# A change to a kernel

A Trainium2 kernel in Tile. Each change is traced through the code before it is run; then its result is given, and at the end why.

## The inputs

From the reference program:

~~~python
D_MODEL = 1024
BATCH = 1
SEQ = 2048
DEPTH = 1
CHUNK = 64
D_MIX = 2 * D_MODEL
SSD_WIDTH = D_MIX // 2
SSD_HEAD_DIM = 64
SSD_HEADS = SSD_WIDTH // SSD_HEAD_DIM
SSD_GROUPS = 2
SSD_STATE = 128
SSD_CONV = 4
SSD_XBC = SSD_WIDTH + 2 * SSD_GROUPS * SSD_STATE
ML_WIDTH = D_MIX - SSD_WIDTH
ML_HEADS = 8
ML_HEAD_DIM = ML_WIDTH // ML_HEADS
ML_CONV = 4
IN_COLS = (SSD_WIDTH + SSD_XBC + SSD_HEADS) + (4 * ML_WIDTH + 2 * ML_HEADS)
MOE_GROUPS = 4
EXPERTS_PER_GROUP = 8
N_EXPERTS = MOE_GROUPS * EXPERTS_PER_GROUP
TOP_K = 2
D_EXPERT = D_MODEL // 2
EPS = 1e-6
STAB_INIT = -1e30
kernel_name = "hybrid_ssd_mlstm_hiermoe_block"
_drawn_inputs = setup_inputs
def setup_inputs(seed: int = 0) -> dict:
    key = jax.random.key(seed)
    ks = jax.random.split(key, 26)
    nrm = lambda k, s, sc: jax.random.normal(k, s, jnp.float32) * sc
    dt0 = jnp.exp(jax.random.uniform(ks[6], (DEPTH, SSD_HEADS), jnp.float32, math.log(1e-3), math.log(1e-1)))
    return {
        "x": jax.random.normal(ks[0], (BATCH, SEQ, D_MODEL), jnp.float32),
        "norm1_w": 1.0 + nrm(ks[1], (DEPTH, D_MODEL), 0.02),
        "w_in": nrm(ks[2], (DEPTH, D_MODEL, IN_COLS), D_MODEL ** -0.5),
        "ssd_conv_w": nrm(ks[3], (DEPTH, SSD_CONV, SSD_XBC), SSD_CONV ** -0.5),
        "ssd_conv_b": nrm(ks[4], (DEPTH, SSD_XBC), 0.02),
        "ssd_dt_bias": dt0 + jnp.log(-jnp.expm1(-dt0)),
        "ssd_a_log": jnp.log(jax.random.uniform(ks[5], (DEPTH, SSD_HEADS), jnp.float32, 1.0, 16.0)),
        "ssd_d": 1.0 + nrm(ks[7], (DEPTH, SSD_HEADS), 0.1),
        "ssd_norm_w": 1.0 + nrm(ks[8], (DEPTH, SSD_WIDTH), 0.02),
        "ml_conv_w": nrm(ks[9], (DEPTH, ML_CONV, 2 * ML_WIDTH), ML_CONV ** -0.5),
        "ml_conv_b": nrm(ks[10], (DEPTH, 2 * ML_WIDTH), 0.02),
        "ml_i_bias": nrm(ks[11], (DEPTH, ML_HEADS), 0.1),
        "ml_f_bias": 3.0 + 3.0 * jax.random.uniform(ks[12], (DEPTH, ML_HEADS), jnp.float32),
        "ml_norm_w": 1.0 + nrm(ks[13], (DEPTH, ML_WIDTH), 0.02),
        "w_out": nrm(ks[14], (DEPTH, D_MIX, D_MODEL), D_MIX ** -0.5),
        "norm2_w": 1.0 + nrm(ks[15], (DEPTH, D_MODEL), 0.02),
        "router_g_w": nrm(ks[16], (DEPTH, D_MODEL, MOE_GROUPS), D_MODEL ** -0.5),
        "router_g_b": nrm(ks[17], (DEPTH, MOE_GROUPS), 0.01),
        "router_e_w": nrm(ks[18], (DEPTH, D_MODEL, N_EXPERTS), D_MODEL ** -0.5),
        "router_e_b": nrm(ks[19], (DEPTH, N_EXPERTS), 0.01),
        "exp_w_gate": nrm(ks[20], (DEPTH, N_EXPERTS, D_MODEL, D_EXPERT), D_MODEL ** -0.5),
        "exp_w_up": nrm(ks[21], (DEPTH, N_EXPERTS, D_MODEL, D_EXPERT), D_MODEL ** -0.5),
        "exp_w_down": nrm(ks[22], (DEPTH, N_EXPERTS, D_EXPERT, D_MODEL), D_EXPERT ** -0.5),
        "norm_f_w": 1.0 + nrm(ks[23], (D_MODEL,), 0.02),
    }
def setup_inputs(seed=0):
    import zlib
    import numpy as np
    out = dict(_drawn_inputs(seed))
    spreads = {}
    factors = {'ssd_norm_w': 10.332,
     'ml_conv_b': 4.011,
     'ml_i_bias': 64.0,
     'ml_norm_w': 16.059,
     'router_g_b': 28.155,
     'router_e_b': 19.045,
     'norm_f_w': 8.469,
     'norm2_w': 4.923}
    for name, (base, spread) in spreads.items():
        noise = np.random.default_rng([zlib.crc32(name.encode()), seed]).standard_normal(out[name].shape)
        drawn = base * np.exp(spread * noise) if base else spread * noise
        out[name] = __import__('jax').numpy.asarray(drawn.astype(out[name].dtype))
    for name, factor in factors.items():
        out[name] = (out[name] * factor).astype(out[name].dtype)
    return out
~~~

## The kernel

This version passes the check below. Parts that the changes do not touch are left out, as marked.

~~~python
from contextlib import ExitStack
import concourse.bass as bass
import concourse.tile as tile
from concourse import mybir
from concourse._compat import with_exitstack
F32 = mybir.dt.float32
F32R = mybir.dt.float32r
I32 = mybir.dt.int32
U32 = mybir.dt.uint32
AF = mybir.ActivationFunctionType
OP = mybir.AluOpType
PSUM = bass.MemoryType.PSUM
DRAM = bass.MemoryType.DRAM
D = 1024
S = 2048
T = 512
NB = S // T
L = 128
NC = T // L
KD = D // 128
SH = 16
MH = 8
NE = 32
NG = 4
FE = 512
EPS = 1e-6
NEG = -1e30
Z0, X0, B0, DT0, Q0, K0, V0, O0, I0 = 0, 1024, 2048, 2560, 2576, 3600, 4624, 5648, 6672
KSCALE = 128 ** -0.5
RAW, WK, AHEAD, XG = 4, 26, 4, 1
FIRST = 10
WB = 5
def bc(ap, shape):
    return ap.to_broadcast(shape)
@with_exitstack
def hybrid_block_kernel(ctx, tc, x, norm1_w, w_in, ssd_conv_w, ssd_conv_b, ssd_dt_bias, ssd_a_log,
                        ssd_d, ssd_norm_w, ml_conv_w, ml_conv_b, ml_i_bias, ml_f_bias, ml_norm_w,
                        w_out, norm2_w, router_g_w, router_g_b, router_e_w, router_e_b,
                        exp_w_gate, exp_w_up, exp_w_down, norm_f_w, out, nblk=NB, dbg=None):
    nc = tc.nc
    V, A, G, PE = nc.vector, nc.scalar, nc.gpsimd, nc.tensor
    dbg = dbg or {}
    consts = ctx.enter_context(tc.tile_pool(name="consts", bufs=1))
    dram = ctx.enter_context(tc.tile_pool(name="dram", bufs=1, space=DRAM))
    x1d = dram.tile([S, D], F32, name="x1d")
    rx, mx = ExitStack(), ExitStack()
    rt = rx.enter_context(tc.tile_pool(name="rt", bufs=1, side="right"))
    ps_s = ctx.enter_context(tc.tile_pool(name="ps_s", bufs=2, space=PSUM))
    ps_y = ctx.enter_context(tc.tile_pool(name="ps_y", bufs=2, space=PSUM))
    pers = mx.enter_context(tc.tile_pool(name="pers", bufs=1))
    hp = mx.enter_context(tc.tile_pool(name="hp", bufs=2))
    ring = mx.enter_context(tc.tile_pool(name="ring", bufs=5))
    blk = mx.enter_context(tc.tile_pool(name="blk", bufs=1))
    gcol = mx.enter_context(tc.tile_pool(name="gcol", bufs=2))
    wp = mx.enter_context(tc.tile_pool(name="wp", bufs=2))
    tmp = mx.enter_context(tc.tile_pool(name="tmp", bufs=2))
    ps_acc = mx.enter_context(tc.tile_pool(name="ps_acc", bufs=4, space=PSUM))
    def sc(shape, name):
        return ps_s.tile(shape, F32, name=name, tag="sc")
    def x_load(b):
        xt = []
        for i in range(4):
            if i % 2 == 0:
                xi = ring.tile([128, 2, D], F32, name="xi", tag="ring")
            nc.sync.dma_start(xi[:, i % 2, :], x[b * T + i * 128:b * T + i * 128 + 128, :])
            xt.append(xi[:, i % 2, :])
        return xt
    x0 = x_load(0)
    it = tmp.tile([128, 128], I32, name="it", tag="ta")
    G.iota(it, pattern=[[1, 128]], base=0, channel_multiplier=-1)
    ident = consts.tile([128, 128], F32, name="ident")
    V.tensor_scalar(ident, it, 0.0, None, op0=OP.is_equal)
    tri = consts.tile([128, 128], F32, name="tri")
    V.tensor_scalar(tri, it, 0.0, None, op0=OP.is_ge)
    neg = consts.tile([128, 128], F32, name="neg")
    V.tensor_scalar(neg, tri, 1.0, -NEG, op0=OP.subtract, op1=OP.mult)
    ones = consts.tile([128, 128], F32, name="ones")
    V.memset(ones, 1.0)
    selA = consts.tile([128, 24], F32R, name="selA")
    V.tensor_tensor(selA[:, 0:16], ident[:, 0:16], ident[:, 32:48], op=OP.add)
    V.tensor_tensor(selA[:, 16:24], ident[:, 64:72], ident[:, 96:104], op=OP.add)
    selB = consts.tile([64, 8], F32R, name="selB")
    V.tensor_tensor(selB, ident[0:64, 0:8], ident[0:64, 32:40], op=OP.add)
    tris = consts.tile([128, 128], F32, name="tris")
    V.tensor_scalar(tris, it, 0.0, None, op0=OP.is_gt)
    eio = consts.tile([128, NE], F32, name="eio")
    G.iota(eio, pattern=[[1, NE]], base=0, channel_multiplier=0, allow_small_or_imprecise_dtypes=True)
    gio = consts.tile([128, NE], F32, name="gio")
    G.iota(gio, pattern=[[1, NG], [0, NE // NG]], base=0, channel_multiplier=0,
           allow_small_or_imprecise_dtypes=True)
    tio = consts.tile([128, S // 128], F32, name="tio")
    G.iota(tio, pattern=[[128, S // 128]], base=0, channel_multiplier=1, allow_small_or_imprecise_dtypes=True)
    lst = dram.tile([NE * S, 8], I32, name="lst")
    ohs = consts.tile([128, NE], F32, name="ohs")
    V.memset(ohs, 0.0)
    cnt = consts.tile([1, NE + 1], I32, name="cnt")
    pcol = consts.tile([128, 172], F32, name="pcol")
    gb = consts.tile([128, 32], F32, name="gb")
    coef = consts.tile([128, 24], F32, name="coef")
    dco = consts.tile([128, SH], F32, name="dco")
    wg = consts.tile([128, KD, 64], F32R, name="wg")
    selg = consts.tile([64, 32], F32, name="selg")
    V.tensor_tensor(selg, ident[0:64, 0:32], ident[0:64, 32:64], op=OP.add)
    wr = consts.tile([128, KD, 36], F32, name="wr")
    rb = consts.tile([128, 36], F32, name="rb")
    CW_S, CW_M, CB_S, CB_M, N1, NS, NM, N2 = 0, 48, 112, 124, 140, 148, 156, 164
    if True:
        rows = tmp.tile([128, 2, 128], F32, name="rows", tag="th")
        V.memset(rows, 0.0)
        def prow(at, src, n):
            r, j = at % 124, at // 124
            G.dma_start(rows[r:r + n, j, :], src)
# ... lines 113 to 120 left out
        for j, w in ((0, 124), (1, 48)):
            pp = sc([128, 128], "pp")
            PE.transpose(pp[:, :w], rows[:w, j, :], ident[:w, :w])
            V.tensor_copy(pcol[:, j * 124:j * 124 + w], pp[:, :w])
        V.tensor_scalar(pcol[:, 0:N1], pcol[:, 0:N1], 0.5, None, op0=OP.mult)
        V.tensor_scalar(pcol[:, NM:NM + 8], pcol[:, NM:NM + 8], 0.5, None, op0=OP.mult)
        def brow(dst, src):
            nc.sync.dma_start(dst, src.to_broadcast([128, src.shape[1]]))
# ... lines 129 to 136 left out
        wgr = tmp.tile([128, KD, 32], F32, name="wgr", tag="cacc")
        w3 = w_in.rearrange("(k p) c -> p k c", p=128)
        nc.sync.dma_start(wgr[:, :, 0:16], w3[:, :, DT0:DT0 + 16])
        nc.sync.dma_start(wgr[:, :, 16:32], w3[:, :, I0:I0 + 16])
        for k in range(KD):
            n1 = pcol[:, N1 + k:N1 + k + 1]
            A.activation(wg[:, k, 0:32], wgr[:, k, :], AF.Copy, scale=n1)
# ... lines 144 to 148 left out
        nc.sync.dma_start(wr[:, :, 32:36], router_g_w.rearrange("(k p) c -> p k c", p=128))
        for k in range(KD):
            V.tensor_scalar(wr[:, k, :], wr[:, k, :], pcol[:, N2 + k:N2 + k + 1], None, op0=OP.mult)
    def rsqrt(pool, o, v, n):
        s = pool.tile([128, n], I32, name="rs_i", tag="rs_i", bufs=2)
        V.tensor_scalar(s, v.bitcast(I32), 1, None, op0=OP.arith_shift_right)
        V.tensor_scalar(s, s, -1.0, float(0x5F3759DF), op0=OP.mult, op1=OP.add)
        r = s.bitcast(F32)
        t = pool.tile([128, n], F32, name="rs_t", tag="rs_t", bufs=2)
        for i in range(3):
            V.tensor_tensor(t, r, r, op=OP.mult)
            V.scalar_tensor_tensor(t, t, -0.5, v, op0=OP.mult, op1=OP.mult)
            V.scalar_tensor_tensor(o, t, 1.5, r, op0=OP.add, op1=OP.mult)
            r = o
    hist = pers.tile([128, 28, 3], F32, name="hist")
    G.memset(hist, 0.0)
    st = pers.tile([128, 2, T], F32, name="st")
    G.memset(st, 0.0)
    cst = pers.tile([128, MH, 129], F32, name="cst")
    G.memset(cst, 0.0)
    mlast = pers.tile([8, 1], F32, name="mlast")
    V.memset(mlast, NEG)
    zro = tmp.tile([128, T], F32, name="zro", tag="th")
    V.memset(zro, 0.0)
    br1 = pers.tile([128, T], F32R, name="br1")
    V.tensor_copy(br1, zro)
    br2 = pers.tile([64, T], F32R, name="br2")
    V.tensor_copy(br2, zro[0:64])
    def split(hi, lo, src, w=None):
        if w is None:
            A.copy(hi, src)
            V.tensor_tensor(lo, src, hi.bitcast(F32), op=OP.subtract)
        else:
            A.activation(hi, src, AF.Copy, scale=w)
            V.scalar_tensor_tensor(lo, src, w, hi.bitcast(F32), op0=OP.mult, op1=OP.subtract)
    def wpieces(w, r0, nk, c0, scale=None):
        for kp in range(nk // 2):
            raw = wp.tile([128, 2, T], F32, name="raw", tag="raw")
            a = r0 + kp * 256
            nc.sync.dma_start(raw, w[a:a + 256, c0:c0 + T].rearrange("(k p) c -> p k c", p=128))
            for k in range(2):
                hi = wp.tile([128, T], F32R, name="whi", tag="whi", bufs=WB)
                lo = wp.tile([128, T], F32R, name="wlo", tag="wlo", bufs=WB)
                sw = None if scale is None else pcol[:, scale + 2 * kp + k:scale + 2 * kp + k + 1]
                split(hi, lo, raw[:, k, :], sw)
                yield 2 * kp + k, hi, lo
    def accs():
        return [ps_acc.tile([128, T], F32, name="acc", tag="acc") for _ in range(4)]
    def product(kind, w, r0, nk, c0, src, scale=None):
        acc = accs()
        ps = wpieces(w, r0, nk, c0, scale)
        for k0 in range(0, nk, 2):
            two = [next(ps), next(ps)]
            for i in range(4):
                s = slice(i * 128, i * 128 + 128)
                for k, whi, wlo in two:
                    shi, slo = src(k)
                    for n, (a, b) in enumerate(((shi, whi), (slo, whi), (shi, wlo))):
                        f = k == 0 and n == 0
                        e = k == nk - 1 and n == 2
                        if kind == "c":
                            PE.matmul(acc[i], b[:, s], a, start=f, stop=e)
                        else:
                            PE.matmul(acc[i], a[:, s], b, start=f, stop=e)
        return acc
    def conv(ps, ct, dest):
        n, cw, c, b = (12, CW_S, ct, CB_S + ct) if ct < 12 else (16, CW_M, ct - 12, CB_M + ct - 12)
        w = [pcol[:, cw + k * n + c:cw + k * n + c + 1] for k in range(4)]
        raw = tmp.tile([128, T + 3], F32, name="craw", tag="craw")
        G.tensor_copy(raw[:, 0:3], hist[:, ct, :])
        A.copy(raw[:, 3:], ps)
        h = G.tensor_copy(hist[:, ct, :], raw[:, T:T + 3])
        if todo:
            with tc.issue_after(h.ins):
                enlist(*todo.pop(0))
        a = tmp.tile([128, T], F32, name="cacc", tag="cacc")
        A.activation(a, ps, AF.Identity, bias=pcol[:, b:b + 1], scale=w[3])
        for k in range(3):
            V.scalar_tensor_tensor(a, raw[:, k:k + T], w[k], a, op0=OP.mult, op1=OP.add)
        t = tmp.tile([128, T], F32, name="cth", tag="th")
        A.activation(t, a, AF.Tanh)
        V.scalar_tensor_tensor(dest, t, 1.0, a, op0=OP.add, op1=OP.mult)
    def h_prep(xt):
        ssq = gcol.tile([128, 4, 2], F32, name="ssq")
        sst = gcol.tile([128, 4], F32, name="sst")
        rst = gcol.tile([128, 4], F32, name="rst")
        hs = [[hp.tile([128, 4, T], F32R, name=n, tag=n) for n in ("hh", "hl")] for q in range(2)]
        for i in range(4):
            junk = tmp.tile([128, T], F32, name="junk", tag="th")
            for n in range(2):
                A.activation(junk, xt[i][:, n * T:n * T + T], AF.Square, accum_out=ssq[:, i, n:n + 1])
        V.tensor_tensor(sst, ssq[:, :, 0], ssq[:, :, 1], op=OP.add)
        V.tensor_scalar(sst, sst, 1.0 / D, EPS, op0=OP.mult, op1=OP.add)
        rsqrt(gcol, rst, sst, 4)
        for i in range(4):
# ... lines 244 to 247 left out
            for q in range(2):
                tp = sc([128, 4, 128], "tp")
                for k in range(4):
                    kk = 4 * q + k
                    PE.transpose(tp[:, k, :], xt[i][:, kk * 128:kk * 128 + 128], ident)
                hh, hl = (a[:, :, i * 128:i * 128 + 128] for a in hs[q])
                split(hh, hl, tp)
        return [(hs[k // 4][0][:, k % 4, :], hs[k // 4][1][:, k % 4, :]) for k in range(KD)]
    def gates1(hs):
        gp = ps_y.tile([64, T], F32, name="gp", tag="py")
        for k in range(KD):
            for n in range(2):
                PE.matmul(gp, wg[:, k, :], hs[k][n], start=k + n == 0, stop=k + n == KD)
        gs = tmp.tile([64, T], F32, name="gs", tag="cacc")
        A.copy(gs, gp)
# ... lines 263 to 265 left out
        gg = gcol.tile([128, NC, 32], F32, name="gg")
        V.tensor_tensor(gg, gt, bc(gb[:, None, :], [128, NC, 32]), op=OP.add)
        sa = rt.tile([128, NC, 24], F32, name="sa")
        V.tensor_copy(sa[:, :, 0:16], gg[:, :, 0:16])
        V.tensor_scalar(sa[:, :, 16:24], gg[:, :, 24:32], -1.0, None, op0=OP.mult)
        sy = rt.tile([128, NC, 24], F32, name="sy")
        V.scalar_tensor_tensor(sy, sa, -1.0, sa, op0=OP.mult, op1=OP.max)
        A.activation(sy, sy, AF.Exp, scale=-1.0)
        sd = rt.tile([128, NC, 24], F32, name="sd")
        V.tensor_scalar(sd, sy, 2.0, None, op0=OP.add)
        V.reciprocal(sd, sd)
        V.tensor_tensor(sy, sy, sd, op=OP.mult)
        V.tensor_tensor(sd, sy, sy, op=OP.mult)
        sq = rt.tile([128, NC, 24], F32, name="sq")
        V.tensor_scalar(sq, sd, 1.0 / 17, None, op0=OP.mult)
        for d in (15, 13, 11, 9, 7, 5, 3):
            V.scalar_tensor_tensor(sq, sq, 1.0 / d, sd, op0=OP.add, op1=OP.mult)
        V.scalar_tensor_tensor(sq, sq, 1.0, sy, op0=OP.add, op1=OP.mult)
        V.tensor_scalar(sa, sa, 0.0, None, op0=OP.max)
        dt = gcol.tile([128, NC, 24], F32, name="dt")
        V.scalar_tensor_tensor(dt, sq, 2.0, sa, op0=OP.mult, op1=OP.add)
        ad = gcol.tile([128, NC, 24], F32, name="ad")
        V.tensor_tensor(ad, dt, bc(coef[:, None, :], [128, NC, 24]), op=OP.mult)
        return gg, dt, ad
    def gates2(gg, dt, ad):
        cp = sc([128, 2, NC * 24], "cp")
# ... lines 292 to 294 left out
        cs = gcol.tile([128, 2, NC, 24], F32, name="cs")
        V.tensor_copy(cs.rearrange("p t c h -> p t (c h)"), cp)
        cum, tot = cs[:, 0], cs[:, 1]
        eacs = gcol.tile([128, NC, SH], F32, name="eacs")
        A.activation(eacs, cum[:, :, 0:16], AF.Exp)
        etot = gcol.tile([128, NC, SH], F32, name="etot")
        A.activation(etot, tot[:, :, 0:16], AF.Exp)
        dec = gcol.tile([128, NC, SH], F32, name="dec")
        V.tensor_tensor(dec, tot[:, :, 0:16], cum[:, :, 0:16], op=OP.subtract)
        A.activation(dec, dec, AF.Exp)
        vs = gcol.tile([128, NC, MH], F32, name="vs")
        V.tensor_tensor(vs, gg[:, :, 16:24], cum[:, :, 16:24], op=OP.subtract)
        def to_rows(src, n, name):
            r = sc([n, T], name)
            for c in range(NC):
                PE.transpose(r[:, c * L:c * L + L], src[:, c, :], ident)
            return r
        def split_rows(dst, at, n, src):
            A.copy(dst[at:at + n], src)
            V.tensor_tensor(dst[at + 32:at + 32 + n], src, dst[at:at + n].bitcast(F32), op=OP.subtract)
        split_rows(br1, 0, 16, to_rows(cum[:, :, 0:16], 16, "ra"))
        lf = tmp.tile([8, T], F32, name="lf", tag="cacc")
        A.copy(lf, to_rows(ad[:, :, 16:24], 8, "rl"))
        mr = tmp.tile([8, T + 1], F32, name="mr", tag="craw")
# ... lines 319 to 321 left out
        ur = tmp.tile([8, T], F32, name="ur", tag="cacc")
        V.tensor_tensor(ur, to_rows(cum[:, :, 16:24], 8, "rf"), mr[:, 1:], op=OP.subtract)
        ir = tmp.tile([8, T], F32, name="ir", tag="cacc")
# ... lines 325 to 332 left out
        enm = gcol.tile([128, NC, MH], F32, name="enm")
        V.tensor_scalar(enm, mc, -1.0, 88.0, op0=OP.mult, op1=OP.min)
        A.activation(enm, enm, AF.Exp)
        return dt, cum, eacs, etot, dec, vs, enm
    def route_half(n, x1, r, alloc):
        if n == 0:
            r["s2"] = rt.tile([128, 4, 2], F32, name="s2")
            r["l0"] = rt.tile([128, 4, 36], F32, name="l0")
        pl = ps_y.tile([128, 4, 36], F32, name="pl", tag="py")
        for i in range(4):
            junk = alloc([128, T], F32, name="junk", tag="th")
            A.activation(junk, x1[:, i, n * T:n * T + T], AF.Square, accum_out=r["s2"][:, i, n:n + 1])
            tp = sc([128, 4, 128], "tr")
            for k in range(4):
# ... lines 347 to 355 left out
    def route(b, r):
        sq = rt.tile([128, 4], F32, name="rsq")
        lg = rt.tile([128, 4, 40], F32, name="lg")
        V.memset(lg[:, :, 36:40], NEG)
        r2 = rt.tile([128, 4], F32, name="r2")
        V.tensor_tensor(sq, r["s2"][:, :, 0], r["s2"][:, :, 1], op=OP.add)
        V.tensor_scalar(sq, sq, 1.0 / D, EPS, op0=OP.mult, op1=OP.add)
        rsqrt(rt, r2, sq, 4)
        V.tensor_tensor(lg[:, :, 0:36], r["l0"], bc(r2[:, :, None], [128, 4, 36]), op=OP.mult)
        V.tensor_tensor(lg[:, :, 0:36], lg[:, :, 0:36], bc(rb[:, None, :], [128, 4, 36]), op=OP.add)
        mx8 = rt.tile([128, 4, 8], F32, name="mx8")
        ix8 = rt.tile([128, 4, 8], U32, name="ix8")
# ... lines 368 to 370 left out
        gi = rt.tile([128, 4], F32, name="gi")
        V.tensor_copy(gi, ix8[:, :, 0])
        ge = rt.tile([128, 4, 4], F32, name="ge")
        V.tensor_tensor(ge, lg[:, :, 32:36], bc(mx8[:, :, 0:1], [128, 4, 4]), op=OP.subtract)
        A.activation(ge, ge, AF.Exp)
        pg = rt.tile([128, 4], F32, name="pg")
        V.tensor_reduce(pg, ge, axis=mybir.AxisListType.X, op=OP.add)
        V.reciprocal(pg, pg)
        em = rt.tile([128, 4, NE], F32, name="em", tag="em")
        V.tensor_tensor(em, bc(gio[:, None, :], [128, 4, NE]), bc(gi[:, :, None], [128, 4, NE]), op=OP.is_equal)
# ... lines 381 to 385 left out
        ei = rt.tile([128, 4, 2], F32, name="ei")
        V.tensor_copy(ei, ix8[:, :, 0:2])
        gt = rt.tile([128, 4, 2], F32, name="gates")
        ex = rt.tile([128, 4], F32, name="ex")
        V.tensor_tensor(ex, mx8[:, :, 1], mx8[:, :, 0], op=OP.subtract)
        A.activation(ex, ex, AF.Exp)
        sm = rt.tile([128, 4], F32, name="sm")
        V.tensor_scalar(sm, ex, 1.0, None, op0=OP.add)
        V.reciprocal(sm, sm)
        V.tensor_tensor(gt[:, :, 0], sm, pg, op=OP.mult)
        V.tensor_tensor(gt[:, :, 1], gt[:, :, 0], ex, op=OP.mult)
        oh = rt.tile([128, 2, 4, NE], F32, name="oh")
# ... lines 398 to 400 left out
        ob = rt.tile([128, 4, NE], F32, name="ob", tag="em")
        V.tensor_tensor(ob, oh[:, 0], oh[:, 1], op=OP.add)
        pre = rt.tile([128, 5, NE], F32, name="pre")
# ... lines 404 to 411 left out
        rk = rt.tile([128, 4, 2], F32, name="rk")
        for n in range(2):
            V.tensor_tensor(oh[:, n], oh[:, n], pr, op=OP.mult)
            V.tensor_reduce(rk[:, :, n], oh[:, n], axis=mybir.AxisListType.X, op=OP.add)
        sl = rt.tile([128, 4, 2], I32, name="sl")
        V.scalar_tensor_tensor(sl, ei, float(S), rk, op0=OP.mult, op1=OP.add)
        tk = tio[:, 4 * b:4 * b + 4]
        key = rt.tile([128, 4, 2], F32, name="key")
        V.tensor_scalar(key, rk, 256.0, float(NE), op0=OP.is_ge, op1=OP.mult)
        V.tensor_tensor(key, key, ei, op=OP.add)
        en = rt.tile([128, 4, 2, 8], I32, name="ent")
        G.memset(en, 0)
        ef = en.bitcast(F32)
        V.tensor_tensor(ef[:, :, 0, 4], key[:, :, 0], key[:, :, 1], op=OP.is_gt)
        V.tensor_tensor(ef[:, :, 1, 4], key[:, :, 0], key[:, :, 1], op=OP.is_lt)
        V.tensor_copy(ef[:, :, 0, 5], ef[:, :, 1, 4])
        last = V.tensor_copy(ef[:, :, 1, 5], ef[:, :, 0, 4])
        V.tensor_copy(en[:, :, :, 0], bc(tk[:, :, None], [128, 4, 2]))
        V.tensor_copy(ef[:, :, :, 2], gt)
        V.tensor_copy(ef[:, :, :, 3], bc(r2[:, :, None], [128, 4, 2]))
        if b == nblk - 1:
            pc = sc([1, NE], "pcnt")
            PE.matmul(pc, ones[:, 0:1], ohs, start=True, stop=True)
            V.tensor_scalar(cnt[:, 0:NE], pc, 127.0, None, op0=OP.add)
            V.tensor_reduce(cnt[:, NE:], cnt[:, 0:NE], axis=mybir.AxisListType.X, op=OP.max)
            V.tensor_scalar(cnt, cnt, 7, None, op0=OP.arith_shift_right)
        return last, en, sl
    def enlist(en, sl, i, n):
        d = G.indirect_dma_start(out=lst, out_offset=bass.IndirectOffsetOnAxis(ap=sl[:, i, n:n + 1], axis=0),
                                 in_=en[:, i, n, :], in_offset=None)
        for o in scat[1:]:
            tc.declare_no_dep(d.ins, o.ins, reason="other entries")
        after(d, scat[:1])
        scat.append(d)
    def after(d, ds):
        for o in ds:
            tc.add_manual_dep(d.ins, o.ins.name, mybir.DependencyInfo(
                mybir.DependencyClass.Sync, mybir.DependencyReason.DATA), reason="the lists")
    scat, todo = [], []
    def moe(x1, rs):
        me = ExitStack()
        wr_ = me.enter_context(tc.tile_pool(name="m_raw", bufs=RAW, reuse_waits="tile"))
        wk = me.enter_context(tc.tile_pool(name="m_w", bufs=WK, reuse_waits="tile"))
        pa = me.enter_context(tc.tile_pool(name="m_pa", bufs=4, space=PSUM, reuse_waits="tile"))
        def take(it, n):
            return [next(it) for _ in range(n)]
        def pieces(e):
            def piece(raw, col, sub):
                hi = wk.tile([128, T], F32R, name="hi", tag="hi")
                lo = wk.tile([128, T], F32R, name="lo", tag="lo")
                if col is not None:
                    w = pcol[:, N2 + col:N2 + col + 1]
                    A.activation(hi, raw, AF.Copy, scale=w)
                    V.scalar_tensor_tensor(lo, raw, w, hi.bitcast(F32), op0=OP.mult, op1=OP.subtract)
                else:
                    A.copy(hi, raw)
                    sub.tensor_tensor(lo, raw, hi.bitcast(F32), op=OP.subtract)
                return hi, lo
            def src(w):
                return w[e] if isinstance(e, int) else w[bass.ds(e, 1)].rearrange("o r c -> (o r) c")
            for kp in range(KD // 2):
                two = []
                for w in (exp_w_gate, exp_w_up):
                    raw = wr_.tile([128, 2, T], F32, name="mraw", tag="mraw")
                    nc.sync.dma_start(raw, src(w)[kp * 256:kp * 256 + 256, :].rearrange("(k p) c -> p k c", p=128))
                    two.append(raw)
                for k in range(2):
                    for r in two:
                        yield piece(r[:, k, :], 2 * kp + k, V)
            for f in range(4):
                raw = wr_.tile([128, 2, T], F32, name="mraw", tag="mraw")
                nc.sync.dma_start(raw, src(exp_w_down)[f * 128:f * 128 + 128, :].rearrange("p (n c) -> p n c", n=2))
                for n in range(2):
                    yield piece(raw[:, n, :], None, (V, G)[n])
        with tc.tile_pool(name="m_r", bufs=2, side="right", reuse_waits="tile") as mr:
            route_half(1, x1, rs, mr.tile)
            last, en, sl = route(nblk - 1, rs)
            for i in range(4):
                for n in range(2):
                    enlist(en, sl, i, n)
        it = pieces(0)
        with tc.issue_after(last.ins):
            w = take(it, FIRST)
        rx.close()
        mp = me.enter_context(tc.tile_pool(name="m_x", bufs=2, reuse_waits="tile"))
        nf = mp.tile([128, D], F32, name="nf", bufs=1)
        nc.sync.dma_start(nf, norm_f_w.to_broadcast([128, D]))
        xgs = [[mp.tile([128, D], F32, name="xg%d%d" % (i, t), bufs=1) for t in range(2)] for i in range(XG)]
        pvs = [mp.tile([128, D], F32, name="pv%d" % t, bufs=1) for t in range(2)]
        for t in [a for two in xgs for a in two] + pvs:
            V.memset(t, 0.0)
        def gather(dst, src, en):
            G.indirect_dma_start(out=dst, out_offset=None, in_=src,
                                 in_offset=bass.IndirectOffsetOnAxis(ap=en[:, 0:1], axis=0),
                                 bounds_check=S - 1, oob_is_err=False)
        def tsplit(src, n, name, bufs):
            hi = mp.tile([128, n, 128], F32R, name=name + "h", bufs=bufs)
            lo = mp.tile([128, n, 128], F32R, name=name + "l", bufs=bufs)
            for q in range(n // 4):
                p = sc([128, 4, 128], "mt")
                for k in range(4):
                    PE.transpose(p[:, k, :], src[:, (4 * q + k) * 128:(4 * q + k) * 128 + 128], ident)
                split(hi[:, 4 * q:4 * q + 4, :], lo[:, 4 * q:4 * q + 4, :], p)
            return hi, lo
        def fetch(ats, xg):
            r = []
            for at, g in zip(ats, xg):
                en = mp.tile([128, 8], I32, name="en", bufs=8)
                after(nc.sync.dma_start(en, lst[at, :]), scat)
                gather(g, x1d, en)
                r.append((en, g))
            return r
        def turn(xs):
            return [(en, *tsplit(g, KD, "x", 4)) for en, g in xs]
        def up(w, xs):
            ps = [[pa.tile([128, T], F32, name=n, tag="pa") for n in ("pg", "pu")] for _ in xs]
            for k in range(KD):
                for (en, xh, xl), pp in zip(xs, ps):
                    for p, (wh, wl) in zip(pp, (w[2 * k], w[2 * k + 1])):
                        for n, (a, ww) in enumerate(((xh, wh), (xl, wh), (xh, wl))):
                            PE.matmul(p, a[:, k, :], ww, start=k == 0 and n == 0, stop=k == KD - 1 and n == 2)
            hs = []
            for (en, xh, xl), (pg, pu) in zip(xs, ps):
                rs = en.bitcast(F32)[:, 3:4]
                sg = mp.tile([128, T], F32, name="sg", bufs=2)
                A.activation(sg, pg, AF.Silu, scale=rs)
                h = mp.tile([128, T], F32, name="h", bufs=2)
                V.scalar_tensor_tensor(h, pu, rs, sg, op0=OP.mult, op1=OP.mult)
                hs.append((en, h))
            return hs
        def down(w, hs):
            m = len(hs)
            sq = mp.tile([128, m], F32, name="sq%d" % m)
            for t, (en, h) in enumerate(hs):
                gather(pvs[t], out, en)
            for t, (en, h) in enumerate(hs):
                pv = pvs[t]
                hh, hl = tsplit(h, 4, "h", 2)
                for n in range(2):
                    py = ps_y.tile([128, T], F32, name="pyd", tag="py")
                    for f in range(4):
                        wh, wl = w[16 + 2 * f + n]
                        for i, (a, ww) in enumerate(((hh, wh), (hl, wh), (hh, wl))):
                            PE.matmul(py, a[:, f, :], ww, start=f == 0 and i == 0, stop=f == 3 and i == 2)
                    s = slice(n * T, n * T + T)
                    V.scalar_tensor_tensor(pv[:, s], py, en.bitcast(F32)[:, 2:3], pv[:, s], op0=OP.mult, op1=OP.add)
                o = mp.tile([128, D], F32, name="o", bufs=2)
                A.activation(o, pv, AF.Square, accum_out=sq[:, t:t + 1])
            V.tensor_scalar(sq, sq, 1.0 / D, EPS, op0=OP.mult, op1=OP.add)
            r = mp.tile([128, m], F32, name="r%d" % m)
            rsqrt(mp, r, sq, m)
            for t, (en, h) in enumerate(hs):
                ef = en.bitcast(F32)
                V.tensor_scalar(r[:, t:t + 1], r[:, t:t + 1], ef[:, 4:5], ef[:, 5:6], op0=OP.mult, op1=OP.add)
                o = mp.tile([128, D], F32, name="o", bufs=2)
                A.activation(o, nf, AF.Identity, scale=ef[:, 4:5], bias=ef[:, 5:6])
                V.scalar_tensor_tensor(o, pvs[t], r[:, t:t + 1], o, op0=OP.mult, op1=OP.mult)
                G.indirect_dma_start(out=out, out_offset=bass.IndirectOffsetOnAxis(ap=en[:, 0:1], axis=0),
                                     in_=o, in_offset=None, bounds_check=S - 1, oob_is_err=False)
        def rows(e):
            return [slice(e * S + t * 128, e * S + t * 128 + 128) for t in range(2)]
        late = None
        xs = turn(fetch(rows(0), xgs[0]))
        w += list(it)
        it = iter(())
        for e in range(NE):
            more = e + 1 < NE
            w += list(it)
            if more:
                xn = fetch(rows(e + 1), xgs[(e + 1) % XG])
            if more:
                xn = turn(xn)
            hs = up(w, xs)
            if more:
                xs = xn
            if late:
                down(*late)
            late = (w, hs)
            if more:
                it = pieces(e + 1)
                w = take(it, AHEAD)
        down(*late)
        nmax = nc.values_load(cnt[0:1, NE:NE + 1], min_val=0, max_val=S // 128)
        with tc.If(nmax > 2):
            for e in range(NE):
                nt = nc.values_load(cnt[0:1, e:e + 1], min_val=0, max_val=S // 128)
                with tc.If(nt > 2):
                    w = list(pieces(e))
                    with tc.For_i(2, nt, 1) as t:
                        down(w, up(w, turn(fetch([bass.ds(t * 128 + e * S, 128)], xgs[0][:1]))))
        me.close()
    hs = h_prep(x0)
    gate = gates2(*gates1(hs))
    for b in range(nblk):
        t0 = b * T
        dt, cum, eacs, etot, dec, vs, enm = gate
        def hsrc(k, hs=hs):
            return hs[k]
        acc = product("c", w_in, 0, KD, B0, hsrc, N1)
        bn, ct, cbm = [], [], []
        bt = []
        for j in range(4):
            g = j % 2
            if j < 2:
                t = tmp.tile([128, T], F32, name="bt", tag="m", bufs=3)
                bt.append(t)
            else:
                t = blk.tile([128, T], F32, name="ct%d" % g)
                ct.append(t)
            conv(acc[j], 8 + j, t)
        for g in range(2):
            p = sc([128, NC, 128], "tb")
            for c in range(NC):
                PE.transpose(p[:, c, :], bt[g][:, c * L:c * L + L], ident)
            t = blk.tile([128, NC, 128], F32, name="bn%d" % g)
            A.copy(t, p)
            bn.append(t)
            p = sc([128, NC, L], "cb")
            for c in range(NC):
                s = slice(c * L, c * L + L)
                PE.matmul(p[:, c, :], bt[g][:, s], ct[g][:, s], start=True, stop=True)
            t = blk.tile([128, NC, L], F32, name="cbm%d" % g)
            V.tensor_tensor(t, p, bc(tri[:, None, :], [128, NC, L]), op=OP.mult)
            cbm.append(t)
        def ssd_x(g):
            acc = product("c", w_in, 0, KD, X0 + g * T, hsrc, N1)
            xs = ring.tile([128, NC, T], F32, name="xs", tag="ring")
            for j in range(4):
                xc = tmp.tile([128, T], F32, name="xc", tag="m", bufs=3)
                conv(acc[j], 4 * g + j, xc)
                p = sc([128, NC, 128], "tx")
                for c in range(NC):
                    PE.transpose(p[:, c, :], xc[:, c * L:c * L + L], ident)
                A.copy(xs[:, :, j * 128:j * 128 + 128], p)
            return xs
        def v64(ap):
            return ap.rearrange("p (h d) -> p h d", d=64)
        def h64(ap):
            return bc(ap[:, :, None], [128, 8, 64])
        def ssd_scan(g, xs):
            hg = slice(8 * g, 8 * g + 8)
            for half in range(2):
                py = [ps_y.tile([128, T], F32, name="py", tag="py") for _ in range(2)]
                xd = []
                for ci in range(2):
                    c = 2 * half + ci
                    t = tmp.tile([128, T], F32, name="xd", tag="ta")
                    G.tensor_tensor(v64(t), v64(xs[:, c, :]), h64(dt[:, c, hg]), op=OP.mult)
                    xd.append(t)
                for q in range(4):
                    ar = sc([128, 2, 2, L], "ar")
                    sg = tmp.tile([128, 2, 2, L], F32, name="sg", tag="sg")
# ... lines 664 to 672 left out
                    m = tmp.tile([128, 2, 2, L], F32, name="m", tag="m", bufs=3)
# ... lines 674 to 676 left out
                    for j in range(2):
                        s = slice((2 * q + j) * 64, (2 * q + j) * 64 + 64)
                        for ci in range(2):
                            PE.matmul(py[ci][:, s], m[:, j, ci], xd[ci][:, s], start=True, stop=True)
                for ci in range(2):
                    c = 2 * half + ci
                    xe = tmp.tile([128, T], F32, name="xe", tag="tb")
# ... lines 684 to 689 left out
                    y = tmp.tile([128, T], F32, name="y", tag="tb")
                    V.tensor_tensor(v64(y), v64(pi), h64(eacs[:, c, hg]), op=OP.mult)
                    V.tensor_tensor(st[:, g], st[:, g], pS, op=OP.add)
                    V.tensor_tensor(y, y, py[ci], op=OP.add)
                    G.tensor_tensor(v64(xs[:, c, :]), v64(xs[:, c, :]), h64(dco[:, hg]), op=OP.mult)
                    G.tensor_tensor(xs[:, c, :], xs[:, c, :], y, op=OP.add)
        def transposed(src, nw):
            mh = blk.tile([128, 4, T], F32R, name="mh")
            ml = blk.tile([128, 4, T], F32R, name="ml")
            for j in range(4):
                p = sc([128, NC, 128], "tm")
                for c in range(NC):
                    PE.transpose(p[:, c, :], src(c, j), ident)
                w = pcol[:, nw + j:nw + j + 1]
                pf = p.rearrange("p c l -> p (c l)")
                A.activation(mh[:, j], pf, AF.Copy, scale=w)
                V.scalar_tensor_tensor(ml[:, j], pf, w, mh[:, j].bitcast(F32), op0=OP.mult, op1=OP.subtract)
            return mh, ml
        x1 = rt.tile([128, 4, D], F32, name="x1")
        def out_quarter(u, mh, ml, halves=(0, 1)):
            for n in halves:
                acc = product("t", w_out, u * T, 4, n * T, lambda k: (mh[:, k], ml[:, k]))
                for i in range(4):
                    xo = x1[:, i, n * T:n * T + T]
                    V.tensor_tensor(xo, xo, acc[i], op=OP.add)
        def ssd_gate(g, xs):
            acc = product("t", w_in, 0, KD, Z0 + g * T, hsrc, N1)
            sy2 = gcol.tile([128, 4], F32, name="sy2")
            for i in range(4):
                t = tmp.tile([128, T], F32, name="zt", tag="th")
                A.activation(t, acc[i], AF.Tanh, scale=0.5)
                z = tmp.tile([128, T], F32, name="zz", tag="cacc")
                V.scalar_tensor_tensor(z, t, 1.0, acc[i], op0=OP.add, op1=OP.mult)
                V.tensor_tensor(xs[:, i, :], xs[:, i, :], z, op=OP.mult)
                A.activation(t, xs[:, i, :], AF.Square, accum_out=sy2[:, i:i + 1])
            V.tensor_scalar(sy2, sy2, 1.0 / T, 4.0 * EPS, op0=OP.mult, op1=OP.add)
            ry = gcol.tile([128, 4], F32, name="ry")
            rsqrt(gcol, ry, sy2, 4)
            for i in range(4):
                V.tensor_scalar(xs[:, i, :], xs[:, i, :], ry[:, i:i + 1], None, op0=OP.mult)
        def ssd_out(g, xs):
            mh, ml = transposed(lambda c, j: xs[:, c, j * 128:j * 128 + 128], NS + 4 * g)
            out_quarter(g, mh, ml)
        def ml_qk(c0, ct0, u):
            dst = ring.tile([128, 4, T], F32, name="qk", tag="ring")
            acc = product("c", w_in, 0, KD, c0 + u * T, hsrc, N1)
            for j in range(4):
                conv(acc[j], ct0 + 4 * u + j, dst[:, j])
            return dst
        def ml_v(u):
            v = ring.tile([128, NC, 4, 129], F32, name="v", tag="ring")
            G.memset(v[:, :, :, 128:129], 1.0)
            acc = product("t", w_in, 0, KD, V0 + u * T, hsrc, N1)
            for i in range(4):
                A.copy(v[:, i, :, 0:128], acc[i].rearrange("p (j d) -> p j d", d=128))
            return v
        def ml_scan(u, q, k, v):
            for j in range(4):
# ... lines 748 to 750 left out
                sg = tmp.tile([128, NC, L], F32, name="msg", tag="sg")
# ... lines 752 to 755 left out
                for c in range(NC):
                    s = slice(c * L, c * L + L)
                    PE.matmul(sp_[:, c], k[:, j, s], q[:, j, s], start=True, stop=True)
                m = tmp.tile([128, NC, L], F32, name="mm", tag="m", bufs=3)
# ... lines 760 to 763 left out
                cc = tmp.tile([128, NC], F32, name="cc", tag="cc")
# ... lines 765 to 768 left out
                kn = tmp.tile([128, NC, 128], F32, name="kn", tag="ta")
                A.copy(kn, tk)
                vw = tmp.tile([128, NC, 129], F32, name="vw", tag="tb")
                V.scalar_tensor_tensor(vw, v[:, :, j, :], KSCALE, bc(sg[:, :, L - 1:L], [128, NC, 129]),
                                       op0=OP.mult, op1=OP.mult)
                for c in range(NC):
                    s = slice(c * L, c * L + L)
                    if c % 2 == 0:
                        pn = ps_y.tile([128, 2, 129], F32, name="pn", tag="py")
# ... lines 778 to 784 left out
            dn = gcol.tile([128, NC, 4], F32, name="dn")
# ... lines 786 to 789 left out
            mv = gcol.tile([128, NC, 4, 2], F32, name="mv")
            for c in range(NC):
                for j in range(4):
                    s6 = gcol.tile([128, 6], F32, name="s6", bufs=4)
                    V.bn_stats(s6, v[:, c, j, 0:128])
                    V.bn_aggr(mv[:, c, j, :], s6)
            va = gcol.tile([128, NC, 4], F32, name="va")
# ... lines 797 to 799 left out
            rs = gcol.tile([128, NC, 4], F32, name="rs")
# ... lines 801 to 806 left out
        def ml_gate(u, v):
            acc = product("t", w_in, 0, KD, O0 + u * T, hsrc, N1)
            for i in range(4):
                t = tmp.tile([128, T], F32, name="ot", tag="th")
                A.activation(t, acc[i], AF.Tanh, scale=0.5)
                V.scalar_tensor_tensor(v[:, i, :, 0:128], t.rearrange("p (j d) -> p j d", d=128), 1.0,
                                       v[:, i, :, 0:128], op0=OP.add, op1=OP.mult)
        def ml_out(u, v):
            return transposed(lambda c, j: v[:, c, j, 0:128], NM + 4 * u)
        if b == 0:
            pad = tmp.tile([128, 32, 8], I32, name="pad", tag="th")
# ... lines 818 to 829 left out
        ssd_out(0, xs0)
        k0 = ml_qk(K0, 20, 0)
        ssd_out(1, xs1)
        v0 = ml_v(0)
        ml_scan(0, q0, k0, v0)
        q1 = ml_qk(Q0, 12, 1)
        k1 = ml_qk(K0, 20, 1)
# ... lines 837 to 844 left out
        if more:
            hs = h_prep(xt)
        if more:
            g1 = gates1(hs)
        m1 = ml_out(1, v1)
        out_quarter(3, *m1, halves=(0,))
# ... lines 851 to 861 left out
        if more:
            _, en, sl = route(b, rs)
            todo += [(en, sl, i, n) for i in range(4) for n in range(2)]
    mx.close()
    moe(x1, rs)
_INS = ["x", "norm1_w", "w_in", "ssd_conv_w", "ssd_conv_b", "ssd_dt_bias", "ssd_a_log", "ssd_d", "ssd_norm_w",
# ... lines 868 to 870 left out
def kernel(**inputs):
# ... lines 872 to 876 left out
    for name in _INS:
# ... lines 878 to 881 left out
        args.append(nc.dram_tensor(f"in_{name}_dram", a.shape, mybir.dt.from_np(a.dtype), kind="ExternalInput").ap())
    args.append(nc.dram_tensor("out_0_dram", (S, D), F32, kind="ExternalOutput").ap())
    with tile.TileContext(nc) as tc:
        hybrid_block_kernel(tc, *args)
    r = _run(nc, [arrays], core_ids=[0])
    return _np.asarray(r.results[0]["out_0_dram"]).reshape(1, S, D)
~~~

## The check

Each version is built for the chip and then run in the instruction-level simulator with its race detector on. The run must end, and the outputs must be finite and agree with the reference within bounds. A version can fail by a data race, a semaphore race, a deadlock, NaN or inf, wrong values, a read of memory that it has not written, or a refusal by the build. The simulator fills memory that was never written with NaN and refuses most reads of bytes that still belong to an earlier tile. Tile gives a tile its slot at its first write; tiles of one tag take their slots in the order in which the code first writes them, while other ready work may be reordered; a deadlock over slots is found when the kernel is built.

## Change 1, to the kernel above

~~~diff
--- before.py
+++ after.py
@@ -28,6 +28,7 @@
 Z0, X0, B0, DT0, Q0, K0, V0, O0, I0 = 0, 1024, 2048, 2560, 2576, 3600, 4624, 5648, 6672
 KSCALE = 128 ** -0.5
 RAW, WK, AHEAD, XG = 4, 26, 4, 1
+HALVES = 2
 FIRST = 10
 WB = 5
 def bc(ap, shape):
@@ -523,13 +524,23 @@
             return r
         def turn(xs):
             return [(en, *tsplit(g, KD, "x", 4)) for en, g in xs]
-        def up(w, xs):
+        def tiles(nt, body):
+            body(0)
+            if nt is not None:
+                with tc.If(nt > 1):
+                    body(1)
+        def length(e):
+            return nc.values_load(cnt[0:1, e:e + 1], engines=(mybir.EngineType.PE,), min_val=0, max_val=S // 128)
+        def up(w, xs, nt=None):
             ps = [[pa.tile([128, T], F32, name=n, tag="pa") for n in ("pg", "pu")] for _ in xs]
-            for k in range(KD):
-                for (en, xh, xl), pp in zip(xs, ps):
-                    for p, (wh, wl) in zip(pp, (w[2 * k], w[2 * k + 1])):
+            def products(k0, t):
+                en, xh, xl = xs[t]
+                for k in range(k0, k0 + KD // HALVES):
+                    for p, (wh, wl) in zip(ps[t], (w[2 * k], w[2 * k + 1])):
                         for n, (a, ww) in enumerate(((xh, wh), (xl, wh), (xh, wl))):
                             PE.matmul(p, a[:, k, :], ww, start=k == 0 and n == 0, stop=k == KD - 1 and n == 2)
+            for k0 in range(0, KD, KD // HALVES):
+                tiles(nt, lambda t: products(k0, t))
             hs = []
             for (en, xh, xl), (pg, pu) in zip(xs, ps):
                 rs = en.bitcast(F32)[:, 3:4]
@@ -539,24 +550,27 @@
                 V.scalar_tensor_tensor(h, pu, rs, sg, op0=OP.mult, op1=OP.mult)
                 hs.append((en, h))
             return hs
-        def down(w, hs):
+        def down(w, hs, nt=None):
             m = len(hs)
             sq = mp.tile([128, m], F32, name="sq%d" % m)
             for t, (en, h) in enumerate(hs):
                 gather(pvs[t], out, en)
-            for t, (en, h) in enumerate(hs):
-                pv = pvs[t]
-                hh, hl = tsplit(h, 4, "h", 2)
-                for n in range(2):
-                    py = ps_y.tile([128, T], F32, name="pyd", tag="py")
+            ht = [tsplit(h, 4, "h", 2) for en, h in hs]
+            for n in range(2):
+                py = [ps_y.tile([128, T], F32, name="pyd", tag="py") for _ in hs]
+                def products(t):
+                    hh, hl = ht[t]
                     for f in range(4):
                         wh, wl = w[16 + 2 * f + n]
                         for i, (a, ww) in enumerate(((hh, wh), (hl, wh), (hh, wl))):
-                            PE.matmul(py, a[:, f, :], ww, start=f == 0 and i == 0, stop=f == 3 and i == 2)
-                    s = slice(n * T, n * T + T)
-                    V.scalar_tensor_tensor(pv[:, s], py, en.bitcast(F32)[:, 2:3], pv[:, s], op0=OP.mult, op1=OP.add)
+                            PE.matmul(py[t], a[:, f, :], ww, start=f == 0 and i == 0, stop=f == 3 and i == 2)
+                tiles(nt, products)
+                for t, (en, h) in enumerate(hs):
+                    pv = pvs[t][:, n * T:n * T + T]
+                    V.scalar_tensor_tensor(pv, py[t], en.bitcast(F32)[:, 2:3], pv, op0=OP.mult, op1=OP.add)
+            for t in range(m):
                 o = mp.tile([128, D], F32, name="o", bufs=2)
-                A.activation(o, pv, AF.Square, accum_out=sq[:, t:t + 1])
+                A.activation(o, pvs[t], AF.Square, accum_out=sq[:, t:t + 1])
             V.tensor_scalar(sq, sq, 1.0 / D, EPS, op0=OP.mult, op1=OP.add)
             r = mp.tile([128, m], F32, name="r%d" % m)
             rsqrt(mp, r, sq, m)
@@ -581,12 +595,13 @@
                 xn = fetch(rows(e + 1), xgs[(e + 1) % XG])
             if more:
                 xn = turn(xn)
-            hs = up(w, xs)
+            nt = length(e)
+            hs = up(w, xs, nt)
             if more:
                 xs = xn
             if late:
                 down(*late)
-            late = (w, hs)
+            late = (w, hs, nt)
             if more:
                 it = pieces(e + 1)
                 w = take(it, AHEAD)
~~~

### Trace

1. The hunks, in order.
   - Constants: `HALVES = 2` is added; no buffer is touched.
   - `tiles(nt, body)`: runs `body(0)`, then `body(1)` either inside `tc.If(nt > 1)` or, for `nt` None, not at all.
   - `length(e)`: loads `cnt[0:1, e:e + 1]` into a PE register.
   - `up`: the products for tile t become a closure over `ps[t]` (pool `m_pa`, tag `pa`, 4 banks), run in two halves of k.
   - `down`: both `tsplit(h, ...)` calls (tags `hh`, `hl`, bufs 2) come first. For each n, two `py` tiles are named (pool `ps_y`, tag `py`, 2 banks), their products go through `tiles`, and the `pv` updates follow. The squares go in a separate loop.
   - The loop over experts: `nt = length(e)` goes to `up` and is kept in `late`.

2. Who writes `cnt` before `length(0)`? `route(nblk - 1, rs)` writes it under `if b == nblk - 1`. `V.tensor_scalar(cnt[:, 0:NE], pc, 127.0, ...)` adds 127, and `V.tensor_scalar(cnt, cnt, 7, None, op0=OP.arith_shift_right)` shifts. Entry e is therefore ceil(count/128). `moe` calls `route` before the loop, Tile tracks the read after the write, and cnt is in SBUF, which all engines read. The name is ready at its first use.

3. Is the k split still one accumulation? With `KD = 8` and `HALVES = 2`, k0 takes 0 and 4. The first trip runs k = 0..3 and the second 4..7. `start=k == 0 and n == 0` occurs only in the first half, and `stop=k == KD - 1 and n == 2` only in the second. Each p is a whole [128, 512] F32 tile, 2048 bytes, one bank. A group of tile 1 between the halves of tile 0 uses another bank, so its start flag clears nothing of tile 0. The PSUM page of the Trainium skill says that clearing covers only the bank holding the output. `nt` is the same register value for both halves, so tile 1 gets either all 24 matmuls per accumulator or none. The sum is right whenever the branch is taken.

4. Closures: `products(k0, t)` is called at once through the lambda, so k0 is current. In `down`, `products` reads `py` and n of the same trip, because `tiles(nt, products)` runs immediately. Operands are the same `xh`, `xl`, `wh` and `wl` as before, and the outputs stay in PSUM. The indices close on `w[16 + 2 * f + n]`, 16 to 23.

5. Slots of `down`. `hh` and `hl` have 2 slots each, and with m = 2 both tiles are now live together: 2 in 2. `py` needs 2 of 2 slots for n = 0. For n = 1, the first write waits for the `scalar_tensor_tensor` reads of n = 0, which come earlier in the code and do not depend on n = 1. The tag is shared only with uses that are over by then. No cycle there.

6. Slots of `h`. `up(e)` makes two `h` tiles with bufs 2 while the two of e-1 wait for `down(*late)`. The new writes wait for the transposes in `ht = [tsplit(h, 4, "h", 2) for en, h in hs]`. Those transposes depend on nothing from `up(e)` that waits for an `h` slot, and they now stand ahead of both conditional blocks of `down`. That wait is met.

7. Weight ring: 24 pieces per expert, 26 slots. Piece 18 of expert e may take the slot of piece 16 of e-1 (18 - 26 + 24 = 16). That piece is last read by `down(*late)`, emitted after the conditionals of `up(e)`. `up(e)` reads only pieces 0 to 15, so the data dependencies have no cycle. A cycle would need the builder to hold everything after a conditional until everything before it is done. The printed lines do not show that, so it stays a lesser doubt.

8. Now the untaken branch. `ps` names four tiles per expert: pg and pu for t = 0, pg and pu for t = 1. The only writes to `ps[1]` are the matmuls in `products(k0, 1)`, reached only through `with tc.If(nt > 1): body(1)`. The readers follow outside the conditional, for both entries: `for (en, xh, xl), (pg, pu) in zip(xs, ps):` with `A.activation(sg, pg, AF.Silu, scale=rs)` and `V.scalar_tensor_tensor(h, pu, rs, sg, ...)`. Nothing zeroes `ps[1]`. So with nt of 0 or 1, both engines read two banks that their present tiles never received.

9. Must some expert have nt ≤ 1? Each of 2048 tokens enters two lists, 4096 entries over 32 experts. nt > 1 needs at least 129 entries. If all 32 had that, the sum would be at least 32 × 129 = 4128, above 4096. So at least one expert skips, whatever the router draws. The average is exactly 128, so many are expected to.

10. What lies in those banks? Suppose the first skipping expert is e = 0. `m_pa` opens after `mx.close()` released `ps_acc`, also 4 banks of the same size; if the space is reused, the banks hold the `acc` tiles of the mixing phase. If it is a later expert, the banks hold pg and pu of an earlier expert. Either way the bytes belong to an earlier tile, or were never written. The check refuses most reads of bytes of an earlier tile and fills never-written bytes with NaN.

11. Would the values alone matter? Rows past an expert's count come from the list's padding, whose fill is left out. The scatter has `bounds_check=S - 1, oob_is_err=False`, which suggests that padded rows are dropped. Finite garbage would then stay out of `out`. That argues against wrong values, but it does not make the read itself legal: the Silu reads all 128 partitions of `pg`.

12. The same pattern in `down`: `py[1]` is written only in the conditional, while `V.scalar_tensor_tensor(pv, py[t], ...)` runs for t = 0 and 1. For a skipping expert this is a second stale read, later than the one in `up`. `pvs[1]` would also keep garbage from one expert to the next where the gather skips rows.

13. The dynamic loop: `down(w, up(w, turn(fetch(...))))` passes one tile and no `nt`, so `tiles` runs `body(0)` only. `ht`, `py` and `ps` have length 1 there. That path is consistent.

14. Weighing. The unwritten `ps[1]` read is met at the first expert with at most 128 entries, and step 9 makes one certain on every schedule. The `py[1]` read follows in the `down` of the same expert. Less certain are a scheduling cycle around the conditional units (step 7) and a builder that rejects a tile first written only inside a conditional. The forecast is a refused read: the activation on `pg` of tile 1 should touch bytes that still belong to an earlier tile.

Verdict before the run: it reads memory that it has not written, or goes out of bounds (chance of passing: 14 in 100).

### Result

The version read memory that it had not written, or went out of bounds.

~~~text
RuntimeError: Attempt to read data for psum tensor pg_18545 (id: 1050) accessed memory that's potentially conflicting with
  - acc_18033 (line 197, id: 1031)
~~~

## Trying a fix

Steps 8 and 10 found it: `pg_18545` (id 1050) is a tile 1 accumulator whose branch was skipped, and its bank still belongs to `acc_18033` (id 1031, line 197). Step 12's `py[1]` has the same slip. Both need one unconditional, queue-ordered PE write before their branches.

~~~diff
--- before.py
+++ after.py
@@ -534,4 +534,7 @@
         def up(w, xs, nt=None):
             ps = [[pa.tile([128, T], F32, name=n, tag="pa") for n in ("pg", "pu")] for _ in xs]
+            for (en, xh, xl), pp in zip(xs[1:], ps[1:]):
+                for p, (wh, wl) in zip(pp, w):
+                    PE.matmul(p, xh[:, 0, :], wh, start=True, stop=True)
             def products(k0, t):
                 en, xh, xl = xs[t]
@@ -559,4 +562,6 @@
             for n in range(2):
                 py = [ps_y.tile([128, T], F32, name="pyd", tag="py") for _ in hs]
+                for p, (hh, hl) in zip(py[1:], ht[1:]):
+                    PE.matmul(p, hh[:, 0, :], w[16 + n][0], start=True, stop=True)
                 def products(t):
                     hh, hl = ht[t]
~~~

Each tile 1 bank now gets a whole [128, 512] write before its branch. A taken branch starts with `start=True` and overwrites it; a skipped one leaves a finite product for rows that are likely dropped. The counts stay at 4 `pa` and 2 `py` slots. The remaining risks are waits carried across a skipped branch and wrong values from padded rows; neither showed in the first run, which stopped early. Chance of passing: 68 in 100.

The patched version passed the check.

The run confirms that the patched lines pass; the patched version was not run on a chip. It cures the fault and keeps both conditionals, giving up a little of the skipping: four matmuls per expert for tile 1 now run on either branch, two in `up` and two in `down`. The `py` hunk was not tested alone. "Both need one unconditional, queue-ordered PE write" is too strong: nothing printed demands that the PE makes it.

## Why change 1 failed

The rule comes from the message and the stated check: most reads of bytes of an earlier tile are refused. It holds on each path through a run-time condition, so a reader that it covers outside the condition needs a write by its tile on the untaken path too, whether outside the condition or in its other branch. The kernel before the change met it because both tiles' products ran unconditionally, whatever the list lengths.

Whether results on a chip would suffer is unclear: `bounds_check=S - 1` suggests padded rows are dropped, but the `pad` fill is left out.

The trace in hindsight. Step 8 decided it, naming the conditional write, the unconditional Silu and the missing initialisation. Step 9 made a skipped branch certain for some expert. Step 10's first case fits the message, with expert 0 likely. The run reached the simulator, so the doubts of step 7 and step 14 about a build-time cycle or a refused conditional first write are settled for the failing version. No run showed step 12's second fault, `py[1]`, by itself; the patched version mends it as well. Step 11 rests on the left-out padding, as it half admits with "suggests".

To carry over. When writes to a tile move under a run-time condition, check that every reader left outside it finds bytes that this tile has written on the untaken branch, including the first trip.
